# A change to a kernel

A Trainium2 kernel in Tile. Each change is traced through the code before it is run; then its result is given, and at the end why.

## The inputs

From the reference program:

~~~python
D_MODEL = 1024
BATCH = 1
SEQ = 512
DEPTH = 1
HEAD_DIM = 64
N_Q_HEADS = 8
N_KV_HEADS = 2
Q_GROUP = N_Q_HEADS // N_KV_HEADS
ATTN_WIDTH = N_Q_HEADS * HEAD_DIM
KV_WIDTH = N_KV_HEADS * HEAD_DIM
WINDOW = 128
ATTN_BLOCK = 128
ROPE_DIM = HEAD_DIM // 4
ROPE_THETA = 500000.0
N_G_HEADS = 8
G_HEAD_DIM = 64
GMLP_WIDTH = N_G_HEADS * G_HEAD_DIM
CHUNK = 128
MIX_WIDTH = ATTN_WIDTH + GMLP_WIDTH
IN_WIDTH = ATTN_WIDTH + 2 * KV_WIDTH + 2 * GMLP_WIDTH
SPLITS = (ATTN_WIDTH, ATTN_WIDTH + KV_WIDTH, ATTN_WIDTH + 2 * KV_WIDTH,
          ATTN_WIDTH + 2 * KV_WIDTH + GMLP_WIDTH)
N_EXPERTS = 32
TOP_K = 4
D_EXPERT = D_MODEL
SWIGLU_LIMIT = 7.0
SWIGLU_ALPHA = 1.702
EXPERT_BLOCK = 256
LN_EPS = 1e-5
DEEPNORM_ALPHA = (2.0 * DEPTH) ** 0.25
DEEPNORM_BETA = (8.0 * DEPTH) ** -0.25
kernel_name = "hybrid_swa_sink_gmlp_moe_deepnorm"
_first_inputs = setup_inputs
_narrow_inputs = setup_inputs
~~~

The reference program's inputs, by name, type and shape:

~~~text
x: float32 [1, 512, 1024]
positions: int32 [1, 512]
ln_in_g: float32 [1024]
ln_in_b: float32 [1024]
w_in: float32 [1, 1024, 1792]
b_in: float32 [1, 1792]
sinks: float32 [1, 8]
gn_g: float32 [1, 64]
gn_b: float32 [1, 64]
w_s: float32 [1, 8, 128, 128]
b_s: float32 [1, 8, 128]
w_out: float32 [1, 1024, 1024]
b_out: float32 [1, 1024]
ln1_g: float32 [1, 1024]
ln1_b: float32 [1, 1024]
w_router: float32 [1, 1024, 32]
b_router: float32 [1, 32]
w_gate_up: float32 [1, 32, 1024, 2048]
b_gate_up: float32 [1, 32, 2048]
w_down: float32 [1, 32, 1024, 1024]
b_down: float32 [1, 32, 1024]
ln2_g: float32 [1, 1024]
ln2_b: float32 [1, 1024]
~~~

## The kernel

This version passes the check below. Parts that the changes do not touch are left out, as marked.

~~~python
import math
from contextlib import ExitStack, contextmanager
import numpy as np
import concourse.bass as bass
import concourse.tile as tile
from concourse import mybir
from concourse._compat import with_exitstack
from concourse.masks import make_identity
F32 = mybir.dt.float32
F32R = mybir.dt.float32r
BF = mybir.dt.bfloat16
I32 = mybir.dt.int32
# ... lines 13 to 17 left out
PSUM = bass.MemoryType.PSUM
P = 128
D = 1024
S = 512
T = S // P
KT = D // P
HD = 64
NQ = 8
NKV = 2
E = 32
# ... lines 28 to 35 left out
NSPLIT = 6
# ... lines 37 to 57 left out
PLAN = "L SS SS X SS SS X SS SS " + "L " * 13 + "SS SS"
@with_exitstack
def kernel_body(ctx: ExitStack, tc: tile.TileContext, x, pos, gb_in, w_in, b_in, sinks,
                      gn_g, gn_b, w_sT, b_sT, w_out, b_out, ln1_g, ln1_b, w_router, b_router,
                      w_gu, b_gu, w_dn, b_dn, ln2_g, ln2_b, out, plan=PLAN):
    nc = tc.nc
    def rows(ap, n):
        return bass.AP(tensor=ap.tensor, offset=ap.offset, ap=[[0, P], [1, n]])
    const = ctx.enter_context(tc.tile_pool(name="const", bufs=1))
    ring = ctx.enter_context(tc.tile_pool(name="ring", bufs=NRING_A, reuse_waits="tile"))
    split = ctx.enter_context(tc.tile_pool(name="split", bufs=NSPLIT))
    dram = ctx.enter_context(tc.tile_pool(name="dram", bufs=1, space=bass.MemoryType.DRAM))
    h1d = dram.tile([S, D], F32, name="h1d")
    keep = ctx.enter_context(tc.tile_pool(name="keep", bufs=1))
# ... lines 72 to 84 left out
    def ring_tile(shape):
        if len(rings) == 1:
            return ring.tile(shape, F32, name="raw")
        i = turn[0]
        turn[0] = (i + 1) % (NRING_A + NRING_B)
        return rings[0 if i < NRING_A else 1][0].tile(shape, F32, name="raw")
    def load_w(src):
        raw = ring_tile([P, 4, 512])
        nc.sync.dma_start(out=raw, in_=src)
        return raw
# ... lines 95 to 106 left out
    def split_half(src, eng=None):
        hi = split.tile([P, 2, 512], F32R, name="hi")
        lo = split.tile([P, 2, 512], F32R, name="lo")
        nc.scalar.copy(out=hi, in_=src)
# ... lines 111 to 113 left out
        eng.tensor_sub(lo, src, hi)
        return hi, lo
    class Stream:
        def __init__(self):
            self.raw, self.parts, self.taken, self.done = [], {}, 0, 0
        def add(self, raw):
            self.raw.append(raw)
        def ahead(self, eng=None):
            raw = self.raw[self.done // 2]
            self.parts[self.done] = split_half(raw[:, 2 * (self.done % 2):2 * (self.done % 2) + 2], eng)
            self.done += 1
        def take(self, look=LOOK, eng=None):
            q = self.taken
            self.taken += 1
            while self.done <= q + look and self.done < 2 * len(self.raw):
                self.ahead(eng)
            return self.parts.pop(q)
    stream = Stream()
    def neg_rsqrt(pool, dst, src, shape, scale, tag, vec=None):
        w = pool.tile([P, 3] + shape, F32, name=tag, bufs=2)
        a, y, z = w[:, 0], w[:, 1], w[:, 2]
        vec = vec or nc.vector
        vec.tensor_scalar(a, src, scale / 2, EPS / 2, op0=OP.mult, op1=OP.add)
        vec.tensor_scalar(y.bitcast(I32), a.bitcast(I32), -0.5, SEED, op0=OP.mult, op1=OP.add)
        for it in range(3):
            if shape == [1]:
                vec.tensor_scalar(z, y, y, a, op0=OP.mult, op1=OP.mult)
            else:
                vec.tensor_mul(z, y, y)
                vec.tensor_mul(z, z, a)
            if shape == [1]:
                vec.tensor_scalar(dst if it == 2 else y, z, 1.5, y, op0=OP.subtract, op1=OP.mult)
            else:
                vec.scalar_tensor_tensor(dst if it == 2 else y, z, 1.5, y, op0=OP.subtract, op1=OP.mult)
    def finish(pool, mv, n):
        rb = pool.tile([P, 2, n], F32, name="rb%d" % n, bufs=2)
        neg_rsqrt(pool, rb[:, 0], mv[:, :, 1], [n], 1.0, "nr%d" % n)
# ... lines 151 to 156 stand in the diff
    with ExitStack() as pc:
        def rpool(stack, name, bufs):
            return stack.enter_context(tc.tile_pool(name=name, bufs=bufs, side="right", reuse_waits="tile"))
        pw = rpool(pc, "pw", 1)
        wk = rpool(pc, "wk", 2)
        pi = pc.enter_context(ExitStack())
        pin = rpool(pi, "pin", 1)
        p0 = pi.enter_context(ExitStack())
        pst = rpool(p0, "pst", 1)
        xs = x.rearrange("o (t p) d -> p (o t) d", p=P)
        win = w_in.rearrange("o (k p) e -> p (o k) e", p=P)
        gbt = pst.tile([16, P], F32, name="gbt")
        post = pst.tile([P, T], I32, name="post")
        nc.sync.dma_start(out=hn[:, 0], in_=xs[:, 0])
        nc.scalar.dma_start(out=gbt, in_=gb_in)
        nc.scalar.dma_start(out=post, in_=pos)
        raws = [load_w(win[:, 0:4, 0:512])]
        nc.sync.dma_start(out=hn[:, 1], in_=xs[:, 1])
        raws.append(load_w(win[:, 4:8, 0:512]))
        for t in (2, 3):
            nc.sync.dma_start(out=hn[:, t], in_=xs[:, t])
# ... lines 178 to 193 left out
        raw_kv = ring.tile([P, 4, 512], F32, name="raw")
        nc.sync.dma_start(out=raw_kv.rearrange("p a b -> p (a b)").rearrange("p (k n) -> p k n", n=256),
                          in_=win[:, :, 512:768])
        raws.append(raw_kv)
        bin_t = pin.tile([P, 768], F32, name="bin")
        nc.sync.dma_start(out=bin_t, in_=rows(b_in, 768))
        bg_raw = pst.tile([33, D], F32, name="bgr")
        nc.gpsimd.memset(bg_raw, 0.0)
        for p in (0, 32):
            nc.sync.dma_start(out=bg_raw[p:p + 1], in_=bass.AP(tensor=b_in.tensor, offset=b_in.offset + 768,
                                                              ap=[[0, 1], [1, D]]))
# ... lines 205 to 209 left out
        for dst, src in ((sink_t, rows(sinks, NQ)), (bst, b_sT), (gng, rows(gn_g, HD)), (gnb, rows(gn_b, HD)), (wst, w_sT)):
            nc.sync.dma_start(out=dst, in_=src)
        for c in (1280, 768):
            raws += [load_w(win[:, 0:4, c:c + 512]), load_w(win[:, 4:8, c:c + 512])]
        bo = pin.tile([P, D], F32, name="bo")
        nc.sync.dma_start(out=bo, in_=rows(b_out, D))
        wov = w_out.rearrange("o (k p) e -> p (o k) e", p=P)
        gbb = ring_tile([P, 4, 512]).rearrange("p a b -> p (a b)").rearrange("p (a d) -> p a d", d=D)
        for j in range(2):
            nc.sync.dma_start(out=gbb[:, j], in_=bass.AP(tensor=gb_in.tensor, offset=gb_in.offset + j * D,
                                                         ap=[[0, P], [1, D]]))
        for c in (0, 512):
            raws += [load_w(wov[:, 0:4, c:c + 512]), load_w(wov[:, 4:8, c:c + 512])]
        for raw in raws:
            stream.add(raw)
# ... lines 225 to 228 left out
        tT = pw.tile([P, 2, KT, S], F32R, name="tT")
# ... lines 230 to 239 left out
        def bn(t, j):
            if t not in st:
                st[t] = wk.tile([P, 2, 6], F32, name="st%d" % t, bufs=1)
            nc.vector.bn_stats(st[t][:, j], hn[:, t, j * 512:(j + 1) * 512])
        def norm_in(ts):
            mv = wk.tile([P, len(ts), 2], F32, name="mv%d" % len(ts))
            for j, t in enumerate(ts):
                nc.vector.bn_aggr(mv[:, j], st[t])
            r, b = finish(wk, mv, len(ts))
            for j, t in enumerate(ts):
                nc.vector.tensor_scalar(hn[:, t], hn[:, t], r[:, j:j + 1], b[:, j:j + 1], op0=OP.mult, op1=OP.add)
        def turn_in(ts, q, eng):
# ... lines 252 to 256 left out
            for i in range(kn):
                for j, t in enumerate(ts):
                    k = q * kn + i
                    nc.tensor.transpose(pt[:, (i * n + j) * P:(i * n + j + 1) * P], hn[:, t, k * P:(k + 1) * P], ident)
            for i in range(kn):
                k = q * kn + i
                o = pt[:, i * n * P:(i + 1) * n * P]
                if eng == "v":
                    nc.vector.tensor_scalar(hf[:, i], o, gb[:, 0, k:k + 1], gb[:, 1, k:k + 1], op0=OP.mult, op1=OP.add)
# ... lines 266 to 270 left out
        accq = [ps_one() for _ in range(T)]
# ... lines 272 to 285 left out
        def rotary():
# ... lines 287 to 299 left out
            def rnd(dst, src, scale):
                v.tensor_scalar(dst, src, scale, MAGIC, op0=OP.mult, op1=OP.add)
                v.tensor_scalar(dst, dst, -MAGIC, None, op0=OP.add)
# ... lines 303 to 323 left out
            v.tensor_scalar(trm[:, 1], trm[:, 0], math.pi / 2, None, op0=OP.add)
# ... lines 325 to 328 left out
        with in_order():
# ... lines 330 to 334 left out
            wq.append(stream.take(0, nc.vector))
            wq.append(stream.take(0, nc.gpsimd))
# ... lines 337 to 344 left out
            wq.append(stream.take(0, nc.gpsimd))
            wq.append(stream.take(0, nc.gpsimd))
# ... lines 347 to 356 left out
            wkv.append(stream.take(0, nc.gpsimd))
            wkv.append(stream.take(0, nc.gpsimd))
            for _ in rot:
# ... lines 360 to 375 left out
            bg = pin.tile([33, D], F32R, name="bg")
# ... lines 377 to 388 left out
        kT = att.tile([P, NKV, 2, S], F32R, name="kT")
# ... lines 390 to 406 left out
        def gating():
            for c, dst in ((512, gv), (0, gu)):
                acc = [ps_one() for _ in range(T)]
                for q in range(4):
                    hi, lo = stream.take(3, nc.gpsimd)
# ... lines 412 to 420 left out
            acc = [ps_one() for _ in range(T)]
            parts = [stream.take(1 - q, nc.gpsimd) for q in range(2)]
# ... lines 423 to 431 left out
        def spatial(g):
# ... lines 433 to 436 left out
            for j in range(4):
                h = 4 * g + j
                gs = gu[:, :, h * HD:(h + 1) * HD]
                nc.vector.scalar_tensor_tensor(gs, pmv[j], bst[:, h:h + 1], gs, op0=OP.add, op1=OP.mult)
        def turn_out(t, k0):
            src = gu if k0 else qk
            pt = ps_m()
            for k in range(4):
                nc.tensor.transpose(pt[:, k * P:(k + 1) * P], src[:, t, k * P:(k + 1) * P], ident)
# ... lines 446 to 453 left out
        def run(n):
            for _ in range(n):
# ... lines 456 to 484 left out
        A = {}
        empty = [att.tile([P, 4, P], F32, name="sb", bufs=2) for _ in range(2)]
        for sb in empty:
            nc.gpsimd.memset(sb, NEG)
        def scores(n, g):
# ... lines 490 to 500 left out
            A[n, g] = sp, sb
        def largest(n, g):
            sp, sb = A[n, g]
# ... lines 504 to 506 left out
            nc.vector.reduce_max(sm[:, 0], sb, axis=AX.X)
# ... lines 508 to 510 left out
            A[n, g] = sb, sm
        def exps(n, g):
            sb, sm = A[n, g]
# ... lines 514 to 517 left out
        def turn_p(n, g):
            sb, sm = A[n, g]
# ... lines 520 to 531 left out
            A[n, g] = pcur, pprv, sm
        def values(n, g):
            pcur, pprv, sm = A[n, g]
# ... lines 535 to 541 left out
            A[n, g] = po, sm
        def weighted(n, g):
            po, sm = A.pop((n, g))
# ... lines 545 to 547 left out
        def gate_norm():
            gm = pin.tile([P, 2, T, NQ], F32, name="gm")
            sq = [gu[:, t:t + 2].rearrange("p t (h d) -> p t h d", d=HD) for t in (0, 2)]
            sh = [P, 2, NQ, HD]
            for t in (0, 2):
                nc.vector.reduce_sum(gm[:, 0, t:t + 2], gvh[:, t:t + 2], axis=AX.X)
                nc.vector.tensor_scalar(gm[:, 0, t:t + 2], gm[:, 0, t:t + 2], 1.0 / HD, None, op0=OP.mult)
                nc.gpsimd.tensor_tensor(gvh[:, t:t + 2], gvh[:, t:t + 2],
                                        gm[:, 0, t:t + 2, :, None].to_broadcast(sh), op=OP.subtract)
# ... lines 557 to 560 left out
            for t in (0, 2):
                nc.vector.reduce_sum(gm[:, 1, t:t + 2], sq[t // 2], axis=AX.X)
            yield
            neg_rsqrt(pin, gm[:, 0], gm[:, 1], [T, NQ], 1.0 / HD, "nr8")
            for t in (0, 2):
                gt = gvh[:, t:t + 2]
                eng = nc.gpsimd if t == 0 else nc.vector
                eng.tensor_tensor(gt, gt, gm[:, 0, t:t + 2, :, None].to_broadcast(sh), op=OP.mult)
# ... lines 569 to 571 left out
        def residual_in():
# ... lines 573 to 575 left out
            for t in range(T):
                nc.gpsimd.tensor_mul(hn[:, t], hn[:, t], gbb[:, 0])
                nc.gpsimd.tensor_add(hn[:, t], hn[:, t], gbb[:, 1])
# ... lines 579 to 581 left out
        def slot(i):
            a, b = ((divmod(j, 2)) if 0 <= j < 2 * T else None for j in (i, i - 1))
# ... lines 584 to 607 left out
        with in_order():
# ... lines 609 to 611 left out
            for q in range(4):
                for t in (2, 3):
                    query(t, q)
                if q:
                    stream.ahead(nc.gpsimd)
# ... lines 617 to 637 left out
            for i in range(2 * T + 1):
# ... lines 639 to 641 left out
                elif i in (3, 5):
                    next(gn)
                elif i > 5:
# ... lines 645 to 655 left out
            for _ in res:
# ... lines 657 to 661 left out
        rings.append((ring_b, NRING_B))
        wk2 = rpool(pc, "wk2", 2)
        l1 = [wk2.tile([P, D], F32, name="bc") for _ in range(2)]
        nc.sync.dma_start(out=l1[0], in_=rows(ln1_g, D))
        nc.sync.dma_start(out=l1[1], in_=rows(ln1_b, D))
        nc.scalar.activation(l1[0], l1[0], AF.Copy, scale=-1.0)
        wr = wk2.tile([P, KT, E], F32, name="wr", bufs=1)
        nc.sync.dma_start(out=wr, in_=w_router.rearrange("o (k p) e -> p (o k) e", p=P))
        lb = wk2.tile([KT, P], F32, name="lb", bufs=1)
        nc.sync.dma_start(out=lb, in_=ln1_b.rearrange("o (k p) -> (o k) p", p=P))
        brt = wk2.tile([P, E], F32, name="brt", bufs=1)
        nc.sync.dma_start(out=brt, in_=rows(b_router, E))
        wrh = wk2.tile([P, KT, 2, E], F32R, name="wrh", bufs=1)
# ... lines 675 to 687 left out
        itok = rt.tile([P, S], F32, name="itok")
        iota(itok, S)
        oneb = rt.tile([P, P], BF, name="oneb")
        nc.gpsimd.memset(oneb, 1.0)
        before = rt.tile([P, P], BF, name="before")
# ... lines 693 to 698 left out
        nc.vector.tensor_scalar(base, ie, -1.0, float(E - 1), op0=OP.mult, op1=OP.add)
# ... lines 700 to 704 left out
            nc.vector.tensor_add(tmpc[:, 0:1], tmpc[:, 0:1], tmpc[:, 3:4])
        nc.vector.tensor_scalar(tmpc[:, 1:2], tmpc[:, 0:1], 0.0, 1.0e6 - (E - 1), op0=OP.is_equal, op1=OP.mult)
        nc.vector.tensor_scalar(tmpc[:, 2:3], tmpc[:, 0:1], -1.0, float(E - 1), op0=OP.mult, op1=OP.add)
        nc.vector.tensor_add(tmpc[:, 2:3], tmpc[:, 2:3], tmpc[:, 1:2])
        zro = rt.tile([P, E], F32, name="zro")
        nc.gpsimd.memset(zro, 0.0)
        aux = rt.tile([P, T, E, 4], F32R, name="aux")
        aux0 = rt.tile([P, T, 4], F32R, name="aux0")
        tok = rt.tile([P, T, 2], F32R, name="tok")
        for t in range(T):
            nc.vector.tensor_copy(aux[:, t, :, 3], zro)
            nc.vector.tensor_scalar(aux[:, t, :, 0], zro, prow, float(t * P), op0=OP.add, op1=OP.add)
            nc.vector.tensor_copy(aux0[:, t, 3:4], zro[:, 0:1])
            nc.vector.tensor_scalar(tok[:, t], zro[:, 0:2], prow, float(t * P), op0=OP.add, op1=OP.add)
            nc.vector.tensor_scalar(aux0[:, t, 0:1], zro[:, 0:1], prow, float(t * P), op0=OP.add, op1=OP.add)
        two = wk2.tile([2 * E, E], F32, name="two", bufs=1)
# ... lines 721 to 727 stand in the diff
        G = keep.tile([P, T, E], F32, name="G")
        M2 = rt.tile([P, T, 4, E], BF, name="M2")
        M2f = rt.tile([P, T, E], F32, name="M2f")
        def hidden():
            return wk2.tile([P, KT, 2, P], F32R, name="hT", bufs=1)
        def router_bias():
            pt = ps_m()
            nc.tensor.transpose(pt[:, 0:KT], lb, ident[0:KT, 0:KT])
            lbT = wk2.tile([P, KT], F32, name="lbT", bufs=1)
            nc.vector.tensor_copy(lbT, pt[:, 0:KT])
            yield
            pt = ps_m()
            for k in range(KT):
                nc.tensor.matmul(pt[0:1, 0:E], lhsT=lbT[:, k:k + 1], rhs=wr[:, k], start=k == 0, stop=k == KT - 1)
            row = wk2.tile([1, E], F32, name="row", bufs=1)
            nc.vector.tensor_copy(row, pt[0:1, 0:E])
# ... lines 744 to 748 left out
        Q, L = {}, {}
        def second(t, ks):
            if t not in L:
                L[t] = ps_one() if t else ps_pair("accD")[:, 0]
            for k in ks:
                hi, lo = sp2[2 + k // 2]
                three(L[t], t, k, hi[:, k % 2], lo[:, k % 2], k == 0, k == KT - 1)
        def add(t, c):
            if t not in Q:
                Q[t] = wk2.tile([P, 4], F32, name="q1")
            h = hn[:, t, c * 512:(c + 1) * 512]
            a = L[t] if c else first[0][t]
            nc.vector.scalar_tensor_tensor(h, a, 1.0, h, op0=OP.mult, op1=OP.add, accum_out=Q[t][:, c:c + 1])
        def center(t):
            q = Q[t]
# ... lines 764 to 770 stand in the diff
            neg_rsqrt(wk, q[:, 3:4], q[:, 3:4], [1], 1.0 / D, "nr1", nc.gpsimd if t < T - 1 else nc.vector)
        def turn_h(t):
            hT = L[t, "h"] = hidden()
            for c in range(2):
                pt = ps_m()
                for j in range(4):
                    k = c * 4 + j
                    nc.tensor.transpose(pt[:, j * P:(j + 1) * P], L[t, "g"][:, k * P:(k + 1) * P], ident)
                pv = pt.rearrange("p (k q) -> p k q", k=4)
                ks = slice(c * 4, c * 4 + 4)
                nc.scalar.copy(out=hT[:, ks, 0], in_=pv)
                nc.vector.tensor_sub(hT[:, ks, 1], pv, hT[:, ks, 0])
        def logits(t):
            hT, pl = L[t, "h"], L[t]
            for k in range(KT):
                nc.tensor.matmul(pl[0:2 * E, 0:2 * P], lhsT=wrh[:, k].rearrange("p a e -> p (a e)"), rhs=hT[:, k],
                                 start=k == 0, stop=k == KT - 1)
            lt = wk.tile([2 * E, 2 * P], F32, name="lt")
            nc.scalar.copy(out=lt, in_=pl[0:2 * E, 0:2 * P])
            L[t, "t"] = lt
        def gather_logits(t):
            lt = L[t, "t"]
            pl = L[t, "l"] = ps_m()
            for j in range(2):
                nc.tensor.matmul(pl[:, 0:E], lhsT=lt[:, j * P:(j + 1) * P], rhs=two, start=j == 0, stop=j == 1)
        def scaled(t):
            r, g = Q[t][:, 3:4], L[t, "g"]
            if t < T - 1:
                nc.scalar.activation(hn[:, t], g, AF.Copy, scale=r)
                nc.gpsimd.tensor_add(hn[:, t], hn[:, t], l1[1])
            else:
# ... lines 802 to 808 stand in the diff
            m8 = wk.tile([P, 8], F32, name="m8")
            i8 = wk.tile([P, 8], U32, name="i8")
            tk = rt.tile([P, 4, 4], F32, name="tk%d" % (t % 2))
            nc.vector.max(out=m8, in_=lg)
            nc.vector.tensor_scalar(tk[:, 2, 0:1], m8[:, 0:1], -1.0, None, op0=OP.mult)
            nc.scalar.activation(tk[:, 1], m8[:, 0:4], AF.Exp, bias=tk[:, 2, 0:1], scale=1.0,
                                 accum_out=tk[:, 2, 1:2])
            nc.vector.max_index(i8, m8, lg)
            nc.vector.tensor_copy(tk[:, 0], i8[:, 0:4])
            eq = rt.tile([P, 4, E], F32, name="eq%d" % (t % 2))
            sh = [P, 4, E]
            nc.vector.tensor_tensor(eq, ie[:, None, :].to_broadcast(sh), tk[:, 0, :, None].to_broadcast(sh), op=OP.is_equal)
            nc.vector.reduce_sum(M2f[:, t], eq.rearrange("p j e -> p e j"), axis=AX.X)
            nc.vector.tensor_copy(M2[:, t, 0], M2f[:, t])
            L[t, "k"] = tk, eq
        def gates(t):
            tk, eq = L[t, "k"]
            sh = [P, 4, E]
            nc.vector.tensor_tensor(eq, eq, tk[:, 1, :, None].to_broadcast(sh), op=OP.mult)
            nc.vector.reduce_sum(G[:, t], eq.rearrange("p j e -> p e j"), axis=AX.X)
            nc.vector.reciprocal(tk[:, 2, 2:3], tk[:, 2, 1:2])
            nc.vector.tensor_scalar(G[:, t], G[:, t], tk[:, 2, 2:3], None, op0=OP.mult)
        pp = []
        def places(t):
            if not pp:
                pp.append(ps_pair("accD")[:, 0])
            o = pp[0][:, t * E:(t + 1) * E]
            for u in range(t):
                nc.tensor.matmul(o, lhsT=oneb, rhs=M2[:, u, 0], start=u == 0, stop=False)
# ... lines 838 to 850 stand in the diff
                            place_own(u)
                if t:
                    turn_h(t - 1)
                if t < T:
                    second(t, range(0, 3))
# ... lines 856 to 862 stand in the diff
                    second(t, range(3, 5))
                if t == 0:
# ... lines 865 to 872 stand in the diff
                if t == 0:
                    next(rb)
# ... lines 875 to 906 stand in the diff
    tabf = tab.bitcast(F32)
    oh0 = rt.tile([P, T, P], F32R, name="oh0")
    with in_order():
        place_own(T - 1)
        pv = pp[0][:, 0:T * E].rearrange("p (t e) -> p t e", e=E)
        v0 = rt.tile([P, T], F32, name="v0")
        nc.vector.scalar_tensor_tensor(v0, pv[:, :, 0], 1.0, M2f[:, :, 0], op0=OP.add, op1=OP.mult)
        for t in range(T):
            nc.vector.tensor_scalar(oh0[:, t], slot1[:, 0:P], v0[:, t:t + 1], None, op0=OP.is_equal)
        pi0 = ps_m()
        for t in range(T):
            nc.tensor.matmul(pi0[:, 0:2], lhsT=oh0[:, t], rhs=tok[:, t], start=t == 0, stop=t == T - 1)
        idx0 = rt.tile([P, 1], I32, name="idx0")
        nc.vector.tensor_copy(idx0, pi0[:, 0:1])
        xg0 = rt.tile([P, D], F32, name="xg0")
        nc.gpsimd.indirect_dma_start(out=xg0, out_offset=None, in_=h1d,
                                     in_offset=bass.IndirectOffsetOnAxis(ap=idx0[:, :1], axis=0))
        XG[u0] = xg0
        gates(T - 1)
        nc.vector.scalar_tensor_tensor(tab[:, 0], pv, 1.0, M2f, op0=OP.add, op1=OP.mult)
    nc.vector.tensor_copy(tab[:, 1], G)
    nc.vector.tensor_sub(tab[:, 2], G, tab[:, 1])
    nc.vector.tensor_copy(aux0[:, :, 1:3], tabf[:, 1:3, :, 0].rearrange("p a t -> p t a"))
    psp.close()
    ps[0] = ctx.enter_context(tc.tile_pool(name="ps", bufs=1, space=PSUM, reuse_waits="tile"))
# ... lines 932 to 938 stand in the diff
        nc.vector.tensor_copy(M2[:, :, 1:4], M2[:, :, 0:1].to_broadcast([P, T, 3, E]))
        pc_ = ps_m()
        for t in range(T):
            nc.tensor.matmul(pc_[:, 0:1], lhsT=M2[:, t].rearrange("p a e -> p (a e)"), rhs=oneb[:, 0:1],
                             start=t == 0, stop=t == T - 1)
        pr_ = ps_m()
        for t in range(T):
            nc.tensor.matmul(pr_[:, 0:E], lhsT=oneb, rhs=M2[:, t, 0], start=t == 0, stop=t == T - 1)
        cc = moe.tile([P, 2], F32, name="cc")
        nc.vector.tensor_copy(cc[:, 0:1], pc_[:, 0:1])
        nc.vector.scalar_tensor_tensor(cc[:, 1:2], cc[:, 0:1], float(E), tmpc[:, 2:3], op0=OP.mult, op1=OP.add)
        rowk = moe.tile([P, E], F32, name="rowk")
        nc.vector.scalar_tensor_tensor(rowk, pr_[:, 0:E], float(E), base, op0=OP.mult, op1=OP.add)
        nc.vector.tensor_scalar(rowk, rowk, cc[:, 1:2], None, op0=OP.is_gt)
        nc.vector.reduce_sum(cc[:, 0:1], rowk, axis=AX.X)
# ... lines 954 to 957 left out
        nc.vector.tensor_copy(order, po_[0:1, 0:E])
    def tables():
        trt = mw.tile([E, 3, S], F32R, name="y")
# ... lines 961 to 978 left out
        nc.gpsimd.memset(capr[:, 0:1 + nx + nl - 1], 128.0)
        if nx:
            nc.gpsimd.memset(capr[:, 1:1 + nx], 192.0)
# ... lines 982 to 984 left out
        nc.vector.reduce_sum(ovs, gover.rearrange("p t e -> p e t"), axis=AX.X)
# ... lines 986 to 989 left out
        nc.vector.reduce_sum(ovt, pg[0:1, 0:E], axis=AX.X)
# ... lines 991 to 996 left out
    def residual():
        wdn = mw.tile([3 * E, S], F32R, name="sh", bufs=1)
        braw = mw.tile([3 * E, D], F32, name="sg")
        for j in range(3):
            nc.gpsimd.dma_start(out=braw[j * E:(j + 1) * E], in_=b_dn[0])
        bdn = mw.tile([3 * E, D], F32R, name="y")
        nc.scalar.copy(out=bdn, in_=braw)
        nc.vector.tensor_sub(bdn[E:E2], braw[E:E2], bdn[E:E2])
        gl = mw.tile([P, T, 3, E], F32, name="oh", bufs=1)
        for j, a in enumerate((1, 1, 2)):
            nc.gpsimd.tensor_copy(gl[:, :, j], tabf[:, a])
        pg = ps_m()
        for t in range(T):
            nc.tensor.transpose(pg[0:3 * E, t * P:(t + 1) * P], gl[:, t].rearrange("p a e -> p (a e)"), ident)
        nc.vector.tensor_copy(wdn, pg[0:3 * E])
        for t in range(T):
            for c in range(2):
                pg = ps_m()
                nc.tensor.matmul(pg, lhsT=wdn[:, t * P:(t + 1) * P], rhs=bdn[:, c * 512:(c + 1) * 512],
                                 start=True, stop=True)
# ... lines 1017 to 1050 stand in the diff
        wq = 64 if pair and not off else P
        for q in range(P // wq):
            for t in range(T):
                nc.vector.tensor_scalar(oh[:, t, q * wq:(q + 1) * wq], slot1[:, off:off + wq],
                                        vpos[:, t, r + q:r + q + 1], None, op0=OP.is_equal)
        yield
        pa = ps_m()
        na = 4 * (P // wq)
        for t in range(T):
            nc.tensor.matmul(pa[:, 0:na], lhsT=oh[:, t],
                             rhs=aux[:, t, r:r + na // 4].rearrange("p r a -> p (r a)"),
                             start=t == 0, stop=t == T - 1)
        sl = mw.tile([P, 4], F32, name="sl", bufs=5)
        idx = mw.tile([P, 1], I32, name="idx", bufs=2)
        for q in range(P // wq):
            h = slice(q * wq, q * wq + wq)
# ... lines 1067 to 1070 left out
        xg = mw.tile([P, D], F32, name="xg", bufs=1)
        nc.gpsimd.indirect_dma_start(out=xg, out_offset=None, in_=h1d,
                                     in_offset=bass.IndirectOffsetOnAxis(ap=idx[:, :1], axis=0))
        XG[u] = xg
        yield
    def prep_t(u):
        pair = u[2]
        xg = XG.pop(u)
# ... lines 1079 to 1101 left out
    def scatter(u):
        sh = mw.tile([P, S], F32R, name="sh", bufs=1)
# ... lines 1104 to 1106 left out
        for t in range(T):
            for c in range(2):
# ... lines 1109 to 1111 left out
                h = hn[:, t, c * 512:(c + 1) * 512]
# ... lines 1113 to 1126 left out
    def drain(g):
        for _ in g:
            pass
    def drain_all():
        while side:
            drain(side.pop(0)[0])
# ... lines 1133 to 1135 left out
    def units(i):
        r, w, m = steps[i]
        if w == "X":
            return [(r, 0, False), (r, P, True)]
        if w == "L":
            return [(r, 0, False)]
        return [(r - m, 0, True)]
    def mms(outs, src, pair, hs, ls, first, last):
        for o, h, l in zip(outs, hs, ls):
            st = src[0]
            nc.tensor.matmul(o, lhsT=st, rhs=h, start=first, stop=False)
            nc.tensor.matmul(o, lhsT=st, rhs=l, start=False, stop=last and pair)
        if not pair:
            for o, h in zip(outs, hs):
                nc.tensor.matmul(o, lhsT=src[1], rhs=h, start=False, stop=last)
    routing()
    pa0 = ps_m()
    for t in range(T):
        nc.tensor.matmul(pa0[:, 0:4], lhsT=oh0[:, t], rhs=aux0[:, t], start=t == 0, stop=t == T - 1)
# ... lines 1155 to 1181 stand in the diff
        us = units(i)
        sels = {}
        for pair in sorted({u[2] for u in us}):
            sels[pair] = mw.tile([P, P], F32R, name="sel%d" % pair, bufs=1)
            nc.vector.tensor_scalar(sels[pair], mhalf[:, int(pair)], perm[:, r:r + 1], None, op0=OP.mult)
        state[i] = dict(us=us, sels=sels, pend=[], hT={}, dn=None)
    groups = []
    for i in range(NS):
        groups += [u for u in units(i) if u not in groups]
    def load_group(u):
        n = groups.index(u)
        if u not in XG:
            yield from prep(u)
            yield 6
        yield from prep_t(u)
        if n + 1 < len(groups):
            yield from prep(groups[n + 1])
    def plan_prep(i, ph):
        if i + 1 >= NS:
            return
        w, (_, w1, m1) = steps[i][1], steps[i + 1]
        if w1 == "S" and m1 == 1:
            return
        nu = units(i + 1)
        if ph == "A" and w != "X":
            side.insert(1 if i == 0 else 0, [load_group(nu[0]), 0])
        if ph == "D0":
            if w == "X":
                side.insert(0, [load_group(nu[0]), 0])
            if w1 == "X":
                side.insert(0, [load_group(nu[1]), 0])
    def swiglu(i, accs, c):
        r, w, m = steps[i]
        st = state[i]
        for u, acc in zip(st["us"], accs):
# ... lines 1217 to 1228 left out
            nc.vector.scalar_tensor_tensor(g[0:n_, 1], g[0:n_, 1], 1.0, g[0:n_, 0], op0=OP.add, op1=OP.mult)
            def tr(u=u, g=g, pair=pair, n_=n_):
# ... lines 1231 to 1234 left out
                d = [mw.tile([P, 4, P], F32R, name="hT%d" % c, bufs=3) for _ in range(1 if pair else 2)]
# ... lines 1236 to 1239 left out
            st["pend"].append(tr)
    def phase_up(i, c):
        st = state[i]
        m = steps[i][2]
        accs = [ps_acc() for _ in st["us"]]
# ... lines 1245 to 1249 left out
        for k in range(KT):
            if k % 2 == 0:
                fetch_next()
            hi, lo = stream.take()
# ... lines 1254 to 1256 left out
            if k >= 3 and waiting["pend"]:
                waiting["pend"].pop(0)()
# ... lines 1259 to 1262 left out
        while waiting["pend"]:
            waiting["pend"].pop(0)()
        swiglu(i, accs, c)
    def phase_down(i, half):
        st = state[i]
        m = steps[i][2]
        while half and st["pend"]:
            st["pend"].pop(0)()
        if half == 0:
            st["dn"] = [ps_acc() for _ in st["us"]]
            if i == NS - 1:
                st["dn"].append(ps_acc())
        for k in range(half * 4, half * 4 + 4):
            if k % 2 == 0:
                fetch_next()
            hi, lo = stream.take()
            for u, a in zip(st["us"], st["dn"]):
                b = st["dn"][1] if i == NS - 1 else a
# ... lines 1281 to 1284 left out
    def settle(left=0):
        while len(scat) > left:
            ent = scat.pop(0)
# ... lines 1288 to 1290 left out
    def output(i, u, a, y, c, end=False):
        m = steps[i][2]
# ... lines 1293 to 1305 left out
    def y_tile(i, u):
        if steps[i][1:] != ("S", 1):
# ... lines 1308 to 1310 left out
    def outputs(i):
        for u, a in zip(state[i]["us"], state[i]["dn"]):
# ... lines 1313 to 1315 left out
            if steps[i][1:] != ("S", 0):
                scat.append([scatter(u), 0])
                side.append(scat[-1])
        state.pop(i - 1, None)
    ov = out.rearrange("o (t p) d -> p (o t) d", p=P)
    def norm_params():
        gb2 = ring.tile([P, 4, 512], F32, name="raw").rearrange("p a b -> p (a b)").rearrange("p (a d) -> p a d", d=D)
        nc.sync.dma_start(out=gb2[:, 0], in_=rows(ln2_g, D))
        nc.sync.dma_start(out=gb2[:, 1], in_=rows(ln2_b, D))
        nc.gpsimd.tensor_scalar(gb2[:, 0], gb2[:, 0], -1.0, None, op0=OP.mult)
        return gb2
    def norm_out(sums, gb2):
        q = rt.tile([P, 2, T], F32, name="q2")
        zs = [ring.tile([P, 4, 512], F32, name="raw") for _ in range(2)]
        z = [zs[t // 2].rearrange("p a b -> p (a b)")[:, t % 2 * D:t % 2 * D + D] for t in range(T)]
        for t in range(T):
            m = q[:, 0, t:t + 1]
            nc.vector.tensor_scalar(m, sums[:, t, 0:1], sums[:, t, 1:2], -1.0 / D, op0=OP.add, op1=OP.mult)
            junk = ps_acc().rearrange("p a b -> p (a b)")
            nc.scalar.activation(junk, hn[:, t], AF.Square, bias=m, scale=1.0, accum_out=q[:, 1, t:t + 1])
        for ts in ((0, 1), (2, 3)):
            for t in ts:
                if t:
                    nc.vector.scalar_tensor_tensor(z[t], hn[:, t], q[:, 0, t:t + 1], gb2[:, 0], op0=OP.add, op1=OP.mult)
            r = q[:, 1, ts[0]:ts[0] + 2]
            neg_rsqrt(rt, r, r, [2], 1.0 / D, "nrz")
            if not ts[0]:
                nc.vector.tensor_mul(q[:, 0, 0:1], q[:, 0, 0:1], q[:, 1, 0:1])
                nc.scalar.activation(z[0], hn[:, 0], AF.Identity, scale=q[:, 1, 0:1], bias=q[:, 0, 0:1])
                nc.gpsimd.tensor_mul(z[0], z[0], gb2[:, 0])
                nc.gpsimd.tensor_add(z[0][:, 0:512], z[0][:, 0:512], gb2[:, 1, 0:512])
        for t in (1, 2, 3):
            nc.vector.scalar_tensor_tensor(z[t], z[t], q[:, 1, t:t + 1], gb2[:, 1], op0=OP.mult, op1=OP.add)
            nc.sync.dma_start(out=ov[:, t], in_=z[t])
        nc.vector.tensor_add(z[0][:, 512:D], z[0][:, 512:D], gb2[:, 1, 512:D])
        nc.scalar.dma_start(out=ov[:, 0], in_=z[0])
    def ending():
        i = NS - 1
        st = state[i]
        u, m = st["us"][0], steps[i][2]
        while st["pend"]:
            st["pend"].pop(0)()
        drain_all()
        gb2 = norm_params()
        sh = mw.tile([P, S], F32R, name="sh", bufs=1)
# ... lines 1361 to 1364 left out
        def place(t, c):
# ... lines 1366 to 1368 left out
            h = hn[:, t, c * 512:(c + 1) * 512]
            nc.vector.scalar_tensor_tensor(h, pt, 1.0, h, op0=OP.mult, op1=OP.add, accum_out=sums[:, t, c:c + 1])
        for c in range(2):
            for k in range(4, KT):
                if k % 2 == 0:
                    hi, lo = stream.take()
# ... lines 1375 to 1382 left out
    for i, ph in seq:
        if ph == "A":
            begin(i)
        if ph in ("A", "D0"):
            plan_prep(i, ph)
        if i == NS - 1 and ph == "D1":
            ending()
            break
        if i == NS - 1 and ph == "D0":
            lo_turn[1] = lo_turn[0]
        if ph in ("A", "B"):
            phase_up(i, int(ph == "B"))
        else:
            phase_down(i, int(ph == "D1"))
        if ph == "D0":
# ... lines 1398 to 1401 left out
        if ph == "D1":
# ... lines 1403 to 1405 left out
    some = nc.values_load(over[0:1, E:E + 1], min_val=0, max_val=S * TOPK)
    with tc.If(some > 0), ExitStack() as po:
        ob = po.enter_context(tc.tile_pool(name="ob", bufs=1))
        ow = po.enter_context(tc.tile_pool(name="ow", bufs=2))
        xa = ob.tile([P, 2, KT, S], F32R, name="xa")
        ha = ob.tile([P, 2, KT, S], F32R, name="ha")
        for t in range(T):
            xt = ow.tile([P, D], F32, name="xt")
            nc.sync.dma_start(out=xt, in_=h1d[t * P:(t + 1) * P, :])
# ... lines 1415 to 1419 left out
        gun = w_gu.rearrange("o e (k p) (g c j) -> o e k p g c j", p=P, g=2, c=4)
        dnn = w_dn.rearrange("o e (k p) (c j) -> o e k p c j", p=P, c=2)
        with tc.For_i(0, E, 1) as rv:
            more = nc.values_load(over[0:1, bass.ds(rv, 1)], min_val=0, max_val=S)
            with tc.If(more > 0):
                ev = nc.sync.value_load(order[0:1, bass.ds(rv, 1)], min_val=0, max_val=E - 1)
                gcol = ow.tile([P, T], F32, name="gcol")
                nc.sync.dma_start(out=gcol, in_=god[:, :, bass.ds(rv, 1)].rearrange("p t o -> p (t o)"))
                def dense(src, c, k, raw_src, accs):
                    raw = ow.tile([P, 512], F32, name="raw2")
                    nc.sync.dma_start(out=raw.rearrange("p (g j) -> p g j", j=raw_src.shape[-1]), in_=raw_src)
                    hi = ow.tile([P, 512], F32R, name="hi2")
                    lo = ow.tile([P, 512], F32R, name="lo2")
                    nc.scalar.copy(out=hi, in_=raw)
                    nc.vector.tensor_sub(lo, raw, hi)
                    for t in range(T):
                        o = accs[t // 2][:, t % 2]
                        a, b = (src[:, j, k, t * P:(t + 1) * P] for j in range(2))
# ... lines 1438 to 1440 left out
                for c in range(4):
                    br = ow.tile([P, 2, 256], F32, name="br")
                    nc.sync.dma_start(out=br, in_=b_gu[0, bass.ds(ev, 1)].rearrange("o (g c j) -> o g c j", g=2, c=4)[
                        :, :, c].to_broadcast([P, 2, 256]))
                    accs = [ps_acc(), ps_acc()]
                    for k in range(KT):
                        dense(xa, c, k, gun[0, bass.ds(ev, 1), k, :, :, c].rearrange("o p g j -> p (o g) j"), accs)
                    for t in range(T):
# ... lines 1449 to 1453 left out
                        nc.vector.scalar_tensor_tensor(g[:, 1], g[:, 1], 1.0, g[:, 0], op0=OP.add, op1=OP.mult)
# ... lines 1455 to 1461 left out
                for c in range(2):
                    accs = [ps_acc(), ps_acc()]
                    for k in range(KT):
                        dense(ha, c, k, dnn[0, bass.ds(ev, 1), k, :, c].rearrange("o p j -> p o j"), accs)
                    for t in range(T):
                        h = hn[:, t, c * 512:(c + 1) * 512]
                        nc.vector.scalar_tensor_tensor(h, accs[t // 2][:, t % 2], gcol[:, t:t + 1], h,
                                                       op0=OP.mult, op1=OP.add)
        sums = ob.tile([P, T, 2], F32, name="sums")
        nc.vector.reduce_sum(sums, hn.rearrange("p t (c d) -> p t c d", c=2), axis=AX.X)
        norm_out(sums, norm_params())
_OUT = (1, 512, 1024)
def _layout(i):
    i = {k: np.asarray(v) for k, v in i.items()}
    a = {
# ... lines 1477 to 1481 left out
        "w_router": i["w_router"], "b_router": i["b_router"], "w_gu": i["w_gate_up"], "b_gu": i["b_gate_up"],
        "w_dn": i["w_down"], "b_dn": i["b_down"], "ln2_g": i["ln2_g"], "ln2_b": i["ln2_b"],
    }
    return {k: np.ascontiguousarray(v) for k, v in a.items()}
def kernel(**inputs):
# ... lines 1487 to 1490 left out
    for name, a in _layout(inputs).items():
        arrays[f"in_{name}_dram"] = a
        args.append(nc.dram_tensor(f"in_{name}_dram", a.shape, mybir.dt.from_np(a.dtype), kind="ExternalInput").ap())
    args.append(nc.dram_tensor("out_0_dram", _OUT, F32, kind="ExternalOutput").ap())
# ... lines 1495 to 1498 left out
~~~

## The check

Each version is built for the chip and then run in the instruction-level simulator with its race detector on. The run must end, and the outputs must be finite and agree with the reference within bounds. A version can fail by a data race, a semaphore race, a deadlock, NaN or inf, wrong values, a read of memory that it has not written, or a refusal by the build. The simulator fills memory that was never written with NaN and refuses most reads of bytes that still belong to an earlier tile. Tile gives a tile its slot at its first write; tiles of one tag take their slots in the order in which the code first writes them, while other ready work may be reordered; a deadlock over slots is found when the kernel is built.

## Change 1, to the kernel above

~~~diff
--- before.py
+++ after.py
@@ -151,6 +151,69 @@
         nc.vector.tensor_mul(rb[:, 1], mv[:, :, 0], rb[:, 0])
         nc.vector.tensor_scalar(rb[:, 0], rb[:, 0], -1.0, None, op0=OP.mult)
         return rb[:, 0], rb[:, 1]
+    words = plan.split()
+    nx, nl, ns = words.count("X"), words.count("L"), 2 * words.count("SS")
+    assert words[0] == "L" and nx + nl + ns == E
+    nxt = {"X": 1, "L": 1 + nx, "SS": nx + nl}
+    steps = []
+    for i, w in enumerate(words):
+        if i == 0:
+            steps.append((0, "L", 0))
+        elif w == "SS":
+            steps += [(nxt[w], "S", 0), (nxt[w] + 1, "S", 1)]
+            nxt[w] += 2
+        else:
+            steps.append((nxt[w], w, 0))
+            nxt[w] += 1
+    cap = [0] * E
+    for r, w, _ in steps:
+        cap[r] = {"X": 192, "L": 128, "S": 64}[w]
+    order = keep.tile([1, E], I32, name="order")
+    guv = w_gu.rearrange("o e (k p q) (g c j) -> o e k p q c g j", p=P, q=2, g=2, c=2)
+    dnv = w_dn.rearrange("o e (k p q) d -> o e k p (q d)", p=P, q=2)
+    regs = {}
+    def expert(i):
+        r = steps[i][0]
+        if i == 0:
+            return 0
+        if r not in regs:
+            regs[r] = nc.sync.value_load(order[0:1, r:r + 1], min_val=0, max_val=E - 1)
+        return regs[r]
+    def fetch(i, j):
+        e = expert(i)
+        raw = ring_tile([P, 4, 512])
+        sel = e if i == 0 else bass.ds(e, 1)
+        if j < 8:
+            c, k = divmod(j, 4)
+            src = guv[0, e, k, :, :, c] if i == 0 else guv[0, sel, k, :, :, c].rearrange("o p q g j -> p (o q) g j")
+            nc.sync.dma_start(out=raw.rearrange("p (q g) j -> p q g j", g=2), in_=src)
+        else:
+            src = dnv[0, e, j - 8] if i == 0 else dnv[0, sel, j - 8].rearrange("o p n -> p (o n)")
+            nc.sync.dma_start(out=raw.rearrange("p a b -> p (a b)"), in_=src)
+        stream.add(raw)
+    def fetch_cols(i, c):
+        raw = ring_tile([P, 4, 512])
+        for j in range(2):
+            src = dnv[0, bass.ds(expert(i), 1), 2 + j].rearrange("o p (q d) -> p (o q) d", q=2)
+            nc.sync.dma_start(out=raw[:, 2 * j:2 * j + 2], in_=src[:, :, c * 512:(c + 1) * 512])
+        stream.add(raw)
+    NS = len(steps)
+    seq = []
+    for i in range(NS):
+        seq.append((i, "A"))
+        if i:
+            seq.append((i - 1, "D1"))
+        seq += [(i, "B"), (i, "D0")]
+    seq.append((NS - 1, "D1"))
+    span = {"A": range(0, 4), "B": range(4, 8), "D0": range(8, 10), "D1": range(10, 12)}
+    todo = [(i, j) for i, ph in seq for j in span[ph]]
+    def fetch_next():
+        if todo:
+            i, j = todo.pop(0)
+            if i < NS - 1 or j < 10:
+                fetch(i, j)
+            else:
+                fetch_cols(i, j - 10)
     ident = const.tile([P, P], F32)
     make_identity(nc, ident)
     hn = keep.tile([P, T, D], F32, name="hn")
@@ -721,7 +784,7 @@
         for j in range(2):
             nc.gpsimd.tensor_copy(two[j * E:(j + 1) * E], ident[j * E:(j + 1) * E, j * E:(j + 1) * E])
         bt = rt.tile([P, D], F32R, name="bt")
-        braw = wk2.tile([P, D], F32, name="braw", bufs=1)
+        braw = wk2.tile([P, D], F32, name="gm", bufs=2)
         for j in range(4):
             nc.sync.dma_start(out=braw[j * E:(j + 1) * E], in_=b_gu[0, :, j // 2 * D:j // 2 * D + D])
         sp2 = [stream.take(5 - q) for q in range(6)]
@@ -764,7 +827,7 @@
             nc.vector.tensor_scalar(q[:, 2:3], q[:, 0:1], q[:, 1:2], -1.0 / D, op0=OP.add, op1=OP.mult)
             junk = wk2.tile([P, D], BF, name="junk", bufs=1)
             nc.scalar.activation(junk, hn[:, t], AF.Square, bias=q[:, 2:3], scale=1.0, accum_out=q[:, 3:4])
-            gm = L[t, "g"] = wk2.tile([P, D], F32, name="gm", bufs=1)
+            gm = L[t, "g"] = wk2.tile([P, D], F32, name="gm", bufs=2)
             for c in range(2):
                 cs = slice(c * 512, c * 512 + 512)
                 nc.vector.scalar_tensor_tensor(gm[:, cs], hn[:, t, cs], q[:, 2:3], l1[0][:, cs], op0=OP.add, op1=OP.mult)
@@ -802,7 +865,8 @@
                 for c in range(2):
                     cs = slice(c * 512, (c + 1) * 512)
                     nc.vector.scalar_tensor_tensor(hn[:, t, cs], g[:, cs], r, l1[1][:, cs], op0=OP.mult, op1=OP.add)
-            (nc.gpsimd if t < T - 1 else nc.scalar).dma_start(out=h1d[t * P:(t + 1) * P, :], in_=hn[:, t])
+        def store(t):
+            nc.scalar.dma_start(out=h1d[t * P:(t + 1) * P, :], in_=hn[:, t])
         def route(t):
             lg = wk.tile([P, E], F32, name="lg")
             nc.vector.scalar_tensor_tensor(lg, L[t, "l"][:, 0:E], Q[t][:, 3:4], brt, op0=OP.mult, op1=OP.add)
@@ -838,13 +902,15 @@
         def place_own(t):
             nc.tensor.matmul(pp[0][:, t * E:(t + 1) * E], lhsT=before, rhs=M2[:, t, 0], start=t == 0, stop=True)
         rb = router_bias()
+        for _ in range(10):
+            fetch_next()
         with in_order():
             for t in range(T + 1):
                 if t < T:
                     for k in range(4, KT):
                         out_half(t, k, sp2)
                     add(t, 0)
-                if t == T:
+                else:
                     for u in range(T):
                         places(u)
                         if u < T - 1:
@@ -856,7 +922,9 @@
                 if t:
                     logits(t - 1)
                 if t == T:
+                    gates(T - 2)
                     scaled(t - 1)
+                    store(t - 1)
                 if t == 0:
                     next(rb)
                 if t < T:
@@ -865,8 +933,10 @@
                     next(rb)
                 if t:
                     gather_logits(t - 1)
+                    if t < T:
+                        scaled(t - 1)
                     route(t - 1)
-                if 1 < t <= T:
+                if 1 < t < T:
                     gates(t - 2)
                 if t < T:
                     second(t, range(5, 7))
@@ -875,32 +945,21 @@
                 if t < T:
                     second(t, range(7, 8))
                     add(t, 1)
+                    if t:
+                        store(t - 1)
                     center(t)
-                if 0 < t < T:
-                    scaled(t - 1)
-                if t == 1:
+                if t == T - 1:
+                    for _ in range(2):
+                        stream.ahead(nc.gpsimd)
+                if t == T:
+                    for _ in range(4):
+                        stream.ahead(nc.gpsimd)
+                if t == 0:
                     nc.scalar.copy(out=bt, in_=braw)
                     for j in (1, 3):
                         nc.gpsimd.tensor_sub(bt[j * E:(j + 1) * E], braw[j * E:(j + 1) * E], bt[j * E:(j + 1) * E])
     moe = late.enter_context(tc.tile_pool(name="moe", bufs=1, reuse_waits="tile"))
     mw = late.enter_context(tc.tile_pool(name="mw", bufs=2, reuse_waits="tile"))
-    words = plan.split()
-    nx, nl, ns = words.count("X"), words.count("L"), 2 * words.count("SS")
-    assert words[0] == "L" and nx + nl + ns == E
-    nxt = {"X": 1, "L": 1 + nx, "SS": nx + nl}
-    steps = []
-    for i, w in enumerate(words):
-        if i == 0:
-            steps.append((0, "L", 0))
-        elif w == "SS":
-            steps += [(nxt[w], "S", 0), (nxt[w] + 1, "S", 1)]
-            nxt[w] += 2
-        else:
-            steps.append((nxt[w], w, 0))
-            nxt[w] += 1
-    cap = [0] * E
-    for r, w, _ in steps:
-        cap[r] = {"X": 192, "L": 128, "S": 64}[w]
     XT, XG, SL, YH = {}, {}, {}, {}
     u0 = (0, 0, False)
     tab = moe.tile([P, 3, T, E], F32R, name="tab")
@@ -932,7 +991,6 @@
     vpos = moe.tile([P, T, E], F32, name="vpos")
     perm = moe.tile([P, E], F32, name="perm")
     permr = moe.tile([E, E], F32R, name="permr")
-    order = keep.tile([1, E], I32, name="order")
     over = keep.tile([1, E + 1], I32, name="over")
     god = dram.tile([P, T, E], F32, name="god")
     def routing():
@@ -1017,34 +1075,6 @@
                 h = hn[:, t, c * 512:(c + 1) * 512]
                 nc.vector.scalar_tensor_tensor(h, h, ALPHA, pg, op0=OP.mult, op1=OP.add)
                 yield
-    guv = w_gu.rearrange("o e (k p q) (g c j) -> o e k p q c g j", p=P, q=2, g=2, c=2)
-    dnv = w_dn.rearrange("o e (k p q) d -> o e k p (q d)", p=P, q=2)
-    regs = {}
-    def expert(i):
-        r = steps[i][0]
-        if i == 0:
-            return 0
-        if r not in regs:
-            regs[r] = nc.sync.value_load(order[0:1, r:r + 1], min_val=0, max_val=E - 1)
-        return regs[r]
-    def fetch(i, j):
-        e = expert(i)
-        raw = ring_tile([P, 4, 512])
-        sel = e if i == 0 else bass.ds(e, 1)
-        if j < 8:
-            c, k = divmod(j, 4)
-            src = guv[0, e, k, :, :, c] if i == 0 else guv[0, sel, k, :, :, c].rearrange("o p q g j -> p (o q) g j")
-            nc.sync.dma_start(out=raw.rearrange("p (q g) j -> p q g j", g=2), in_=src)
-        else:
-            src = dnv[0, e, j - 8] if i == 0 else dnv[0, sel, j - 8].rearrange("o p n -> p (o n)")
-            nc.sync.dma_start(out=raw.rearrange("p a b -> p (a b)"), in_=src)
-        stream.add(raw)
-    def fetch_cols(i, c):
-        raw = ring_tile([P, 4, 512])
-        for j in range(2):
-            src = dnv[0, bass.ds(expert(i), 1), 2 + j].rearrange("o p (q d) -> p (o q) d", q=2)
-            nc.sync.dma_start(out=raw[:, 2 * j:2 * j + 2], in_=src[:, :, c * 512:(c + 1) * 512])
-        stream.add(raw)
     def prep(u):
         r, off, pair = u
         oh = mw.tile([P, T, P], F32R, name="oh", bufs=1)
@@ -1155,27 +1185,10 @@
     SL[u0] = mw.tile([P, 4], F32, name="sl", bufs=5)
     nc.vector.tensor_copy(SL[u0][:, 0:3], pa0[:, 0:3])
     nc.vector.tensor_add(SL[u0][:, 1:2], SL[u0][:, 1:2], SL[u0][:, 2:3])
+    for _ in range(2):
+        fetch_next()
     drain(prep_t(u0))
     side += [[tables(), 0], [residual(), 0]]
-    NS = len(steps)
-    seq = []
-    for i in range(NS):
-        seq.append((i, "A"))
-        if i:
-            seq.append((i - 1, "D1"))
-        seq += [(i, "B"), (i, "D0")]
-    seq.append((NS - 1, "D1"))
-    span = {"A": range(0, 4), "B": range(4, 8), "D0": range(8, 10), "D1": range(10, 12)}
-    todo = [(i, j) for i, ph in seq for j in span[ph]]
-    def fetch_next():
-        if todo:
-            i, j = todo.pop(0)
-            if i < NS - 1 or j < 10:
-                fetch(i, j)
-            else:
-                fetch_cols(i, j - 10)
-    for _ in range(12):
-        fetch_next()
     state = {}
     def begin(i):
         r, w, m = steps[i]
~~~

### Trace

1. The diff, in order.
   - Hunk 1 moves `steps`, `order`, `guv`/`dnv`, `expert`, `fetch`, `fetch_cols`, `seq`, `todo` and `fetch_next` ahead of the pools of the first stage.
   - Hunk 2 puts `braw` into tag "gm" of `wk2` with bufs=2.
   - Hunk 3 raises `gm` in `center` from bufs=1 to 2.
   - Hunk 4 splits the h1d DMA out of `scaled` into `store`, always on the scalar queue.
   - Hunk 5 adds ten `fetch_next` before the loop and turns `if t == T` into `else`.
   - Hunks 6 to 8 move `gates(T-2)`, `scaled(t-1)`, `store` and the `bt` copy, and add 2 + 4 `stream.ahead(nc.gpsimd)`.
   - Hunks 9 to 11 delete the old definitions and the old twelve fetches, and put two after `pa0`.

2. Names. The moved block needs `plan`, `E`, `keep`, `w_gu`, `w_dn`, `ring_tile` and `stream`. `keep` and `ring_tile` stand above it, `stream = Stream()` also, and the rest are arguments or module constants. `order` keeps shape [1, E] and pool `keep`, so bytes do not grow; its first write is still in `routing`. `nx`, `nl` and `steps` are read later. No printed line between rebinds any of them; the left-out lines cannot be checked.

3. Which experts do the early fetches touch? `todo` begins (0,0..3), (0,4..7), (0,8..9), then (1,0), (1,1). The first ten have i = 0, `expert` returns 0 and the source is static: `guv[0, 0, k, :, :, c]` or `dnv[0, 0, j - 8]`. Could one of them read `order` before it is written? The first `value_load` is in fetch eleven, after `routing()` has written `order`. The two late fetches stand after that call. The total of twelve and their order are unchanged.

4. Ring slots for the ten. `rings.append((ring_b, NRING_B))` precedes them, so both pools are in use. Older ring tiles are the projection weights and `gbb`. Halves taken: wq 4, wkv 2, gating 8, out 2, which makes 16; `sp2` takes 6, giving 22, and the 11 raws give exactly 22 halves. All their splits are coded before the ten fetches, since `take(5 - q)` with q = 0 already drives `done` to 22. `gbb` is read in `residual_in`, drained by `for _ in res`. For the slots of these older tiles a fetch therefore waits only for work coded ahead of it. The ring sizes are left out, but a smaller ring would only make later DMAs wait for splits, which do not wait on those DMAs. No other sync DMA is coded in the printed loop, so nothing in it stands behind a waiting fetch on the sync queue.

5. Does `ring_b` overlap memory still used in the loop? It is opened before `wk2`, and both are open pools. `tT` in `pw` belongs to `pc`, also still open. The open pools hold disjoint ranges.

6. Split slots. NSPLIT = 6, and `sp2` holds all six hi and six lo. Can an `ahead` wait for a slot whose last reader comes later? At t = 3 `out_half(3, 4..7)` is the last use of `sp2[0]` and `sp2[1]`. `second(3, range(7, 8))` is the last use of `sp2[5]`, and `second(3, ...)` for lower k ends `sp2[2..4]`. The two aheads stand after all of that. At t = 4 four more follow, making six tiles: halves 22 to 27, raws 11 to 13, fetched by the ten. In phase A `take` gets q = 22 from `parts`. Whatever LOOK is, any further split of half 28 waits for a slot freed by the matmuls of half 22. One take would want seven tiles only if LOOK reached 6. LOOK is left out. With LOOK at 6 the old code, starting with `done` = 22, would have asked for halves 22 to 28 at the same take, so no new demand for half 28 arises: the condition `done <= q + look` gives a take the same upper bound.

7. Tag "gm" with two slots. First writes in code order: `braw` (slot a), gm(0) in `center(0)` (slot b), gm(1), gm(2), gm(3). `braw` is read by the `bt` copy and the two subs, now at t = 0 after `center(0)`, which needs only slot b. gm(1) in `center(1)` wants slot a, whose readers are all in trip 0. gm(2) wants slot b: readers of gm(0) are `turn_h(0)` and `scaled(0)`, both in trip 1. gm(3) wants gm(1), read in trip 2. Bytes: 4096 for `braw` gone, 4096 for the second gm; net zero. `braw` is filled by four 32-row DMAs, all 128 rows.

8. `scaled` and `store`. For t = 1 to 3: `gather_logits(t-1)`, `scaled(t-1)`, `route(t-1)`, then `add(t, 1)`, `store(t-1)`, `center(t)`. `scaled(t-1)` reads `Q[t-1][:, 3:4]` from the previous trip's `center`, and writes hn[:, t-1]. `center(t)` reads hn[:, t] only. At t = 4 `scaled(3)` then `store(3)` run. Stores cover 0, 1, 2, 3: every row of h1d, before the gather into `xg0`. Is the gather ordered behind four scalar-queue DMAs? The Trainium skill on DMA engines says that queue order gives no completion order and that the full semaphore count does; h1d is a Tile DRAM tile, so its write-to-read dependency puts in those waits, and the later `residual` write of hn waits for the store's read likewise. The store waits on the gpsimd add, which waits on an earlier ACT activation, so the ACT queue holds no cycle. A plain fp32 copy is legal on that queue.

9. `gates`. Trip 2 runs gates(0), trip 3 gates(1), trip 4 gates(2) before `route(3)`, and gates(3) later. `route(2)` in trip 3 rewrites tk0/eq0, whose last reader gates(0) ran in trip 2. `route(3)` rewrites tk1/eq1 after gates(1). `L[2, "k"]` exists from trip 3. Four gates in all, none missing before `tab[:, 1]` reads G.

10. `Q` has two slots: Q[2] is first written in `add(2, 0)`, while Q[0]'s last readers, scaled(0) and route(0), are in trip 1. The earlier `scaled` shortens that life. The `else` in place of `if t == T` selects t = 4 alone, and the bank use of `pp` is unchanged. The gpsimd subs of the aheads read SBUF only, as that engine requires.

11. Weighing. No step reached a fault. The riskiest new access is the first write of gm(1) into the slot of `braw`, closed by `nc.scalar.copy(out=bt, in_=braw)` and its subs under `if t == 0`. Next is the early split into six occupied slots, closed by the last `second(3, range(7, 8))` ahead of it. The residue of doubt lies in ring sizes and left-out lines. The forecast is that the version passes.

Verdict before the run: it passes the check (chance of passing: 88 in 100).

### Result

The version passed the check.

## Why change 1 passed

A near version read memory that it had not written, or went out of bounds:

~~~text
RuntimeError: Attempt to read data for sbuf tensor order_73 (id: 6) accessed memory that's uninitialized
~~~

From that version to this one:

~~~diff
--- before.py
+++ after.py
@@ -903,5 +903,5 @@
             nc.tensor.matmul(pp[0][:, t * E:(t + 1) * E], lhsT=before, rhs=M2[:, t, 0], start=t == 0, stop=True)
         rb = router_bias()
-        for _ in range(12):
+        for _ in range(10):
             fetch_next()
         with in_order():
@@ -1186,4 +1186,6 @@
     nc.vector.tensor_copy(SL[u0][:, 0:3], pa0[:, 0:3])
     nc.vector.tensor_add(SL[u0][:, 1:2], SL[u0][:, 1:2], SL[u0][:, 2:3])
+    for _ in range(2):
+        fetch_next()
     drain(prep_t(u0))
     side += [[tables(), 0], [residual(), 0]]
~~~

The line most easily got wrong is the count in `for _ in range(10):`. `todo` starts with (0,0) to (0,9), and for step 0 `expert` executes `return 0`, so those ten fetches read weights at a static index. Entry eleven is (1,0). Step 1 comes from "SS", so `r` is `nx + nl` = 2 + 14 = 16, and `expert` runs `nc.sync.value_load(order[0:1, r:r + 1], ...)`. The printed write of `order` is `nc.vector.tensor_copy(order, po_[0:1, 0:E])` in `routing`, which is called after the loop.

The near version ran `for _ in range(12):` ahead of that loop, so its eleventh fetch loaded a word that nothing had written. The message names `order_73` as uninitialized, which fits this exactly. The passing version stops at ten and issues the other two after `routing()` and the `pa0` products, when `order` is written.

The deciding rule is the check's own: memory never written may as a rule not be read by a register load such as `value_load`. Tile can order a read behind a write traced earlier; in the near version no write of `order` had been traced when the load was.

The shared "gm" tag also holds: `braw` is read out in trip 0, before `center(1)` first writes the tile that takes its slot.

On a chip. No chip run of this version is shown, and a pass in the simulator leaves that open.

The trace in hindsight. The forecast was right. Step 3 decided it: ten static fetches, the first `value_load` in fetch eleven, and `routing()` before it. Step 11 nevertheless ranked the "gm" slot as riskiest, while the near run shows that the fetch count was the edge.

Two slips. Step 1, "Hunks 9 to 11 delete the old definitions": the block from `words` to `cap` is deleted in hunk 8. Step 8, "The store waits on the gpsimd add": true for stores 0 to 2 only; in `scaled(3)` the vector engine writes `hn`.

Step 6 rested on the unprinted LOOK, step 4 on unprinted ring sizes and step 2 on left-out lines. The pass settles that this build has no slot deadlock there.

To carry over. When prefetches are hoisted above the code that computes their index, count how many use a static index, and check that the first one that loads a register stays after the write of the tile it reads.
